# A change to a kernel

A Trainium2 kernel in Tile. Each change is traced through the code before it is run; then its result is given, and at the end why.

## The inputs

From the reference program:

~~~python
D_MODEL = 2048
BATCH = 1
SEQ = 512
DEPTH = 2
N_MIXERS = 2
N_ATTN_LAYERS = (DEPTH + 1) // 2
N_RWKV_LAYERS = DEPTH // 2
N_VRES_LAYERS = max(N_RWKV_LAYERS - 1, 0)
DA_HEAD_DIM = 128
DA_VALUE_DIM = 2 * DA_HEAD_DIM
DA_HEADS = D_MODEL // DA_VALUE_DIM
DA_WIDTH = DA_HEADS * DA_VALUE_DIM
DA_IN_COLS = 4 * DA_WIDTH
ROPE_THETA = 10000.0
Q_BLOCK = 128
RW_HEAD_DIM = 64
RW_HEADS = D_MODEL // RW_HEAD_DIM
RW_WIDTH = RW_HEADS * RW_HEAD_DIM
DECAY_RANK = max(32, int(round(1.8 * D_MODEL ** 0.5 / 32)) * 32)
ICLR_RANK = max(32, int(round(1.8 * D_MODEL ** 0.5 / 32)) * 32)
VRES_RANK = max(32, int(round(1.3 * D_MODEL ** 0.5 / 32)) * 32)
RW_IN_COLS = 4 * RW_WIDTH + DECAY_RANK + ICLR_RANK
RW_SPLITS = [RW_WIDTH, 2 * RW_WIDTH, 3 * RW_WIDTH, 4 * RW_WIDTH, 4 * RW_WIDTH + DECAY_RANK]
GN_EPS = 64e-5
NORM_EPS = 1e-6
kernel_name = "hybrid_diffattn_rwkv7_interleaved"
F32 = jnp.float32
~~~

The reference program's inputs, by name, type and shape:

~~~text
x: float32 [1, 512, 2048]
positions: int32 [1, 512]
norm_w: float32 [2, 2048]
da_w_in: float32 [1, 2048, 8192]
da_q_gain: float32 [1, 128]
da_k_gain: float32 [1, 128]
da_lam_q1: float32 [1, 128]
da_lam_k1: float32 [1, 128]
da_lam_q2: float32 [1, 128]
da_lam_k2: float32 [1, 128]
da_subln_w: float32 [1, 256]
da_w_out: float32 [1, 2048, 2048]
rw_w_in: float32 [1, 2048, 8384]
rw_mu: float32 [1, 8384]
rw_w0: float32 [1, 2048]
rw_decay_up: float32 [1, 96, 2048]
rw_a0: float32 [1, 2048]
rw_iclr_up: float32 [1, 96, 2048]
rw_k_k: float32 [1, 2048]
rw_k_a: float32 [1, 2048]
rw_r_k: float32 [1, 32, 64]
rw_gn_w: float32 [1, 2048]
rw_gn_b: float32 [1, 2048]
rw_w_out: float32 [1, 2048, 2048]
rw_vres_down: float32 [0, 2048, 64]
rw_vres_mu: float32 [0, 64]
rw_v0: float32 [0, 2048]
rw_vres_up: float32 [0, 64, 2048]
~~~

## The kernel

This version passes the check below. Parts that the changes do not touch are left out, as marked.

~~~python
import math
from contextlib import ExitStack
import numpy as np
import concourse.bacc as _bacc
import concourse.bass as bass
import concourse.tile as tile
from concourse import mybir
from concourse._compat import with_exitstack
from concourse.bass_utils import run_bass_kernel_spmd
from concourse.masks import make_identity
F32 = mybir.dt.float32
F32R = mybir.dt.float32r
# ... lines 13 to 19 left out
P = 128
D = 2048
T = 512
KT = D // P
NT = T // P
NH = 8
# ... lines 26 to 30 left out
AHEAD, SCAN, SOLVE = 2000, 5000, 4000
# ... lines 32 to 51 left out
def load_w(g, raw, block, k0, ks, queue=None):
    with g.tc.issue_after(g.last) if g.last and not queue else ExitStack():
        ld = (queue or g.nc.sync).dma_start(out=raw[:, ks, :], in_=block[:, k0 + ks.start : k0 + ks.stop, :])
    g.last = ld.ins if g.last and not queue else g.last
# ... lines 56 to 62 left out
def split_w(g, block, kg, cols, k0, raw=None):
    nc = g.nc
    held = raw is not None and block is not None
    if raw is None:
        raw = g.wraw.tile([P, kg, cols], F32, name="wraw", tag="wraw")
        load_w(g, raw, block, k0, slice(0, kg))
    n = kg // 2
    his, los = [], []
    for k in range(0, kg, n):
        hi = g.wh.tile([P, n, cols], F32R, name="wh", tag="wh")
        lo = g.wl.tile([P, n, cols], F32R, name="wl", tag="wl")
        with ExitStack() as after:
            if held and k0 + k < 4:
                for ins in g.made[k0 + k - 1] if k0 + k else [g.made_prm]:
                    after.enter_context(g.tc.issue_after(ins))
            nc.scalar.copy(hi[:], raw[:, k : k + n])
            g.split = nc.vector.tensor_sub(lo[:], raw[:, k : k + n], hi[:].bitcast(F32)).ins
        his.append(hi)
        los.append(lo)
    return Halves(his, n), Halves(los, n)
# ... lines 83 to 88 left out
class Chain:
    def __init__(self, g, steps, delay=0, at=0, rank=SCAN):
        self.steps, self.wait, self.at, self.rank = steps, delay, at, rank
        g.chains.append(self)
    def step(self, g):
        with g.tc.high_priority(offset=self.rank):
# ... lines 95 to 99 left out
        if self.wait is None:
            g.chains.remove(self)
    def finish(self, g):
        while self.wait is not None:
            with g.tc.issue_after(g.m.ins):
                self.step(g)
class Solve:
# ... lines 107 to 110 left out
    def step(self, g, m=None):
        g.at = m
        with g.tc.high_priority(offset=SOLVE):
            self.wait = next(self.steps, None)
        if self.wait is None:
            g.solve = None
    def finish(self, g):
        while self.wait is not None:
            self.step(g)
# ... lines 120 to 132 left out
def unit_tok(g, aH, aL, block, cols, npp=NT, more=None, late=True):
# ... lines 134 to 136 left out
    KG = 1024 // cols
    m = None
    for k0 in range(0, KT, KG):
        raw, fine = g.first.pop(0) if g.first else (None, False)
# ... lines 141 to 157 left out
    for r0, n, ap in pieces:
# ... lines 159 to 163 left out
    ps = g.ps.tile([P, 512], F32, name="prp", tag="pa", bufs=2)
# ... lines 165 to 198 left out
    for i, nm in enumerate(("da_q_gain", "da_k_gain")):
# ... lines 200 to 258 left out
        with g.tc.high_priority(offset=AHEAD):
# ... lines 260 to 294 left out
def attention(g, h, qkT, qkL, sq, vg, gap, rows=None, yT=None):
    nc, w = g.nc, g.work
    V, VL, G = vg.V, vg.VL, vg.G
    blocks = [Ctx() for _ in range(NT)]
    def scores(t):
        b, N = blocks[t], (t + 1) * P
# ... lines 301 to 304 left out
        for c in range(2):
# ... lines 306 to 314 left out
            nc.scalar.activation(p_[:, :N], s[:, :N], AF.Exp, bias=nb[:, c : c + 1],
                                 scale=sq[:, t, c : c + 1], accum_out=sm[:, c : c + 1])
# ... lines 317 to 323 left out
    def turn(t):
        b, N = blocks[t], (t + 1) * P
# ... lines 326 to 328 left out
        b.at = w.tile([P, 512], F32R, name="at", tag="at", bufs=1)
# ... lines 330 to 378 left out
    g.rowsplit = b.ins
    return hh, hl
class Feed:
    def __init__(self, g, src, n, home, ring=8, first=(6, 4)):
        self.g, self.src, self.n, self.home, self.ring, self.raw, self.rows = g, src, n, home, ring, [], []
        self.load(first[0])
        self.split(first[1])
    def load(self, upto):
        for k in range(len(self.raw), min(upto, self.n)):
            self.raw.append(self.home(k))
            self.g.nc.sync.dma_start(out=self.raw[k], in_=self.src[k * P : (k + 1) * P, :])
# ... lines 390 to 402 left out
        self.pairs, self.i = pairs, i
    def __getitem__(self, k):
        return self.pairs[k][self.i]
KP = 8
GROUPS = ((0, 2), (2, 2), (4, 2), (6, 2))
LOW = {"BKT": 2, "VS": 2, "AR": 3, "BK": 1, "LT": 1, "SX": 3}
QH, VH = 0, 1
class Seven:
# ... lines 411 to 427 left out
        with self.g.tc.high_priority(offset=0):
            self.form_sums(i)
    def form_sums(self, i):
        g, k0 = self.g, GROUPS[i][0]
# ... lines 432 to 450 left out
    def fetch(self, raw, k0, half, h, add=False):
        n = raw.shape[1]
        src = self.win[h, half, :, k0 : k0 + n, :]
        with self.ahead:
            if add:
                self.g.nc.gpsimd.dma_start(out=raw, in_=src, accum_op=ALU.add)
            else:
                self.g.nc.sync.dma_start(out=raw, in_=src)
    @property
    def ahead(self):
        return self.g.tc.high_priority(offset=AHEAD)
    def raw(self, n, k0, half, h):
        with self.ahead:
            raw = self.g.wraw.tile([P, n, 512], F32, name="wraw", tag="wraw")[:]
        self.fetch(raw, k0, half, h)
        return [raw]
# ... lines 467 to 469 left out
    def split(self, raws):
        g, out = self.g, []
        with self.ahead:
            for raw in raws:
                for k in range(raw.shape[1]):
                    hi = g.wh.tile([P, 512], F32R, name="wh", tag="wh")
                    lo = g.wl.tile([P, 512], F32R, name="wl", tag="wl")
                    g.nc.scalar.copy(hi[:], raw[:, k])
                    g.nc.vector.tensor_sub(lo[:], raw[:, k], hi[:].bitcast(F32))
                    out.append((hi, lo))
# ... lines 480 to 484 left out
    def product(self, out, lhs, raw, then=None, first=True, end=True):
        for k, n in GROUPS:
            raws = raw(k, n)
            for i, w in enumerate(self.split(raws)):
                for t in range(2):
                    mm3(self.g.nc, out[t][:], *lhs(k + i, t), w[0][:], w[1][:], first and k + i == 0,
                        end and k + i == KP - 1, self.g, True)
            if then:
                then(k, n, raws)
    def copy(self, out, ps):
        with self.g.tc.high_priority(offset=SCAN):
            for o, x in zip(out, ps):
                self.g.nc.scalar.copy(o[:], x[:])
    def take(self, out, x, y, op=ALU.add):
        with self.g.tc.high_priority(offset=SCAN):
            for o, a, b in zip(out, x, y):
                self.g.nc.vector.tensor_tensor(out=o[:], in0=a[:], in1=b[:], op=op)
    def queries(self, q, last):
# ... lines 503 to 506 left out
        with self.g.tc.high_priority(offset=SCAN):
            norm_qk(self.g, q)
        self.turning = Chain(self.g, keys(self.g, q, qkT, 9), 1, self.g.ticks + (42 if last else 34))
        return qkT
    def first_rows(self):
        g = self.g
        pairs = [g.low.tile([P, 2, T], F32, name="yr", tag=t, bufs=LOW[t]) for t in ("LT", "SX", "SX", "SX")]
        g.feed = Feed(g, g.yd, KT - 2, lambda k: pairs[k // 2][:, k % 2] if k < KP else g.spare(k), 6, (KP, 0))
    def head(self, h):
        g, A, B, U, W, T = self.g, self.A, self.B, self.U, self.W, self.T
        q, q01, q23, held = QK(g, 0), [], [], []
        def tile_of(k, n):
            return [T[:, k : k + n]]
        def grow(k0, half):
            def then(k, n, raws):
                self.fetch(T[:, k : k + n], k0 + k, half, h, True)
            return then
        def renew(k, n, raws):
            if h + 1 < NH:
                self.fetch(T[:, k : k + n], KP + k, QH, h + 1)
        def keep(k, n):
            if k + n < KP:
                held.append(self.raw(n, k, VH, h))
            else:
                q23.extend(q.more(2))
                held.append([x[:, None, :] for x in q23])
                for i, x in enumerate(held[-1]):
                    self.fetch(x, k + i, VH, h)
            return held[-1]
        def widen(k, n, raws):
            for i, x in enumerate(raws):
# ... lines 538 to 540 left out
        P3 = self.rows(KP, 0), lambda k, n: self.raw(n, KP + k, VH, h)
        P4 = self.form("S2"), tile_of, grow(KP, VH)
        P5 = self.rows(KP, 1), tile_of, renew
        P6 = self.form("S1"), lambda k, n: held[k // 2]
        P7 = self.form("S4"), tile_of, grow(0, QH)
        sub = ALU.subtract
        if h == 1:
# ... lines 548 to 550 left out
            self.copy(U, A)
            self.product(A, *P1)
            q01.extend(q.more(2))
            self.copy(q01, B)
            self.take(q01, q01, U, sub)
            self.product(B, *P4)
            self.copy(W, A)
            self.take(W, W, U)
            self.product(A, *P6)
            self.take(q01, q01, B, sub)
            self.take(W, W, B)
            A, B = B, A
        else:
            self.product(B, *P7)
            self.product(A, *P2, end=False)
            q01.extend(q.more(2))
            self.copy(q01, B)
            self.product(B, *P1)
            self.copy(U, A)
            if h == NH - 1:
                self.first_rows()
                P4 = P4[0], P4[1], lambda k, n, raws: [grow(KP, VH)(k, n, raws), g.feed.split(k + n)]
            self.product(A, *P4, first=False)
            self.copy(W, B)
            self.product(B, *P6)
            self.take(q01, q01, A, sub)
            self.take(W, W, A)
        self.product(A, *P5)
        self.take(q01, q01, B)
        self.take(q23, B, W, sub)
# ... lines 581 to 583 left out
        self.take(W, W, A)
        for c in [c for c in g.chains if c is not self.turning]:
            c.finish(g)
        vg = VG(g)
        self.take(U, U, B)
        with g.tc.high_priority(offset=AHEAD if h == NH - 1 else 0):
            for t, x in ((2, W[0]), (3, W[1]), (0, U[0]), (1, U[1])):
                vg.convert(g, t, x)
        self.A, self.B = B, A
        return qkT + (q.sq, vg)
NS = 6
KG = 2
FIRST = {0: 8, 1: 0}
PLAIN = (6, 14)
# ... lines 598 to 609 stand in the diff
        for i, homes in enumerate(self.homes):
# ... lines 611 to 617 stand in the diff
                pool, t, m = tags[0]
                both = pool.tile([P, 2, n, 256], F32R, name="f" + nm, tag=t, bufs=m)
                at = [both[:, 0], both[:, 1]]
            else:
                at = [x[0].tile([P, n, 256], F32R, name="f" + nm, tag=x[1], bufs=x[2])[:] if type(x) is tuple else x
                      for x in tags]
            out = []
            for x in range(KG // n):
                hi, lo, v = at[2 * x], at[2 * x + 1], o[:, x * n : (x + 1) * n]
                nc.scalar.copy(hi, v)
                nc.vector.tensor_sub(lo, v, hi.bitcast(F32))
                out += [(hi[:, k], lo[:, k]) for k in range(n)]
            self.at[nm][i] = out
def add_w(g, raw, w, k0, c):
    g.nc.gpsimd.dma_start(out=raw, in_=w[c // 512, :, k0 : k0 + KG, :], accum_op=ALU.add)
class Blocks:
    def __init__(self, g, w, load, rows, sums, c0, x, acc, Ts, banks, done):
        self.g, self.w, self.load, self.rows, self.sums, self.banks, self.done = g, w, load, rows, sums, banks, done
        self.c1, self.c2, self.x, self.acc, self.Ts = c0, c0 + 512, x, acc, Ts
    def products(self, out, lhs, wt, first, end):
        for k in range(KG):
            for t in range(2):
                aH, aL = lhs(k, t)
                mm3(self.g.nc, out[t][:], aH, aL, wt[0][:, k, :], wt[1][:, k, :], first and k == 0,
                    end and k == KG - 1, self.g, True)
    def block(self, k0, t0):
        return lambda k, t: [x[:, t0 + t * P : t0 + (t + 1) * P] for x in self.rows[k0 + k]]
    def prod(self, out, i, form, raw, first=False, end=False):
        wt = split_w(self.g, None, KG, 512, 0, raw)
        if form in PLACES:
            t, kb = PLACES[form]
            lhs = self.block(FIRST[kb] + i * KG, t * 256)
        else:
# ... lines 651 to 667 stand in the diff
                self.g.nc.vector.tensor_tensor(out=a, in0=a, in1=b[:], op=op)
    def first11(self, i):
        if not i:
            self.X = self.banks(0)
        load_w(self.g, self.Ts[i], self.w[self.c1 // 512], FIRST[0] + i * KG, slice(0, KG))
        self.prod(self.X, i, "11", self.Ts[i], i == 0, i == NS // KG - 1)
        add_w(self.g, self.Ts[i], self.w, FIRST[0] + i * KG, self.c2)
        if i == NS // KG - 1:
            self.take("11", self.X)
    def first12(self, i, bank):
        if not i:
            self.y = self.banks(bank)
        if i < NS // KG:
# ... lines 681 to 719 stand in the diff
        self.done("22")
        self.take("21", X)
        z = self.banks(2)
        for i in range(N):
            if i == last and begin:
                begin(g.m)
# ... lines 726 to 742 stand in the diff
        one.first11(i)
# ... lines 744 to 761 stand in the diff
def flat(t):
    n = "abc"[: len(t.shape) - 1]
    n = " ".join(n)
    return t[:].rearrange(f"p {n} -> p ({n})").rearrange("p (k c) -> p k c", k=KG)
def layer0(g, aps):
    nc, tc = g.nc, g.tc
    lx = ExitStack()
    g.lc = lx.enter_context(tc.tile_pool(name="lc0", bufs=1))
    with ExitStack() as cx:
        tmpc = cx.enter_context(tc.tile_pool(name="tmpc", bufs=1))
# ... lines 772 to 775 left out
        def load_x(xt, cs, at):
            with tc.issue_after(g.last) if g.last else ExitStack():
                g.last = nc.sync.dma_start(
                    out=xt[:, :, at], in_=aps["x"][0, :, cs].rearrange("(t p) c -> p t c", p=P)).ins
        def load_first(k0, ks, queue=None):
            return load_w(g, g.first[k0 // 2][0], aps["da_w_in"][0, 0], k0, ks, queue)
        warm = g.ps.tile([P, 512], F32, name="warm", tag="pa", bufs=2)
        def warm_up(n, m=None):
            for _ in range(n):
                with tc.issue_after(m) if m else ExitStack():
                    m = nc.tensor.matmul(warm[:, :P], g.ident[:], g.ident[:], start=True, stop=True).ins
            return m
        with tc.high_priority(offset=AHEAD):
            xs += [xp.tile([P, NT, 512], F32, name=f"x{cb}") for cb in range(4)]
            g.first += [(g.wraw.tile([P, 2, 512], F32, name="wraw", tag="wraw"), i == 0) for i in range(3)]
# ... lines 791 to 795 left out
            on = g.const.tile([P, 1], F32, name="on")
            nc.vector.memset(on[:], 0.0)
            g.on = on
            with tc.issue_after(first):
                nc.scalar.copy(on[:], on[:])
# ... lines 801 to 809 left out
        g.last = None
        g.hH, g.hL, g.made = [], [], []
        def more(n, m):
            for k in range(len(g.hH), min(n, KT)):
                ps = g.ps.tile([P, 512], F32, name="xT", tag="pa", bufs=2)
                cb, c0 = k // 4, k % 4 * P
                for t in range(NT):
                    with tc.issue_after(m.ins if m else warmed):
                        last = nc.tensor.transpose(ps[:, t * P : (t + 1) * P], xs[cb][:, t, c0 : c0 + P], g.ident[:])
                if k == 0:
                    warm_up(7, last.ins)
                with tc.high_priority(offset=AHEAD):
                    g.made.append(make_h(g, ps, k))
        qk0 = unit_tok(g, g.hH, g.hL, aps["da_w_in"][0, 0], 512, more=more)
        sc = g.tmpc.tile([P, NT, 4], F32, name="ssc")
        for cb in range(4):
            for t in range(NT):
                junk = xp.tile([P, 512], F32, name="junkx", tag="junkx")
                with tc.issue_after(g.made[min(4 * cb + 4 + t, KT - 1)][0]):
                    nc.scalar.activation(junk[:], xs[cb][:, t, :], AF.Square, accum_out=sc[:, t, cb : cb + 1])
        nc.vector.reduce_sum(ss[:], sc[:], AX.X)
        nc.vector.tensor_scalar(ss[:], ss[:], 1.0 / D, EPS, ALU.mult, ALU.add)
# ... lines 832 to 835 left out
        with tc.issue_after(g.made[9][0]), tc.issue_after(g.made[9][1]):
# ... lines 837 to 840 left out
        with tc.issue_after(g.made[9][1]):
# ... lines 842 to 846 left out
    with ExitStack() as cx:
        g.work = cx.enter_context(tc.tile_pool(name="work", bufs=2))
# ... lines 849 to 853 left out
        for c in list(g.chains):
            c.finish(g)
        out = VG(g)
        with tc.high_priority(offset=AHEAD):
            for t in range(NT):
                out.convert(g, t, vg[t])
        before = qkT + (q.sq, out)
# ... lines 861 to 867 left out
        Tt = g.work.tile([P, KP, 512], F32, name="Tt", tag="T", bufs=1)
        g.spare = lambda k: Tt[:, (0, 1, 2, 3, 6, 7)[k % 6]]
        feed, rows = g.feed, g.feed.rows
        ch = Chain(g, attention(g, NH - 1, *before, 20, rows, Tt[:, 4:6]), 8)
        g.ssx = g.const.tile([P, NT, 4], F32, name="ssx")
        g.hH, g.hL, xs = [], [], []
        def new_x(cb):
# ... lines 875 to 877 left out
            elif cb == 2:
                xq = Tokens([w.tile([P, 512], F32, name="xq", tag="t1", bufs=4) for _ in range(NT)])
            else:
                both = [w.tile([P, 2, 512], F32, name="xq", tag=t, bufs=1) for t in ("VL", "V")]
                xq = Tokens([x[:, i] for x in both for i in range(2)])
            xs.append(xq)
        def store_x(cb, t):
            xr = xs[cb][:, t, :]
            junk = g.ps.tile([P, 512], F32, name="junkx", tag="pb")
            with tc.high_priority(offset=SCAN):
                nc.scalar.activation(junk[:], xr, AF.Square, accum_out=g.ssx[:, t, cb : cb + 1])
            nc.scalar.dma_start(out=g.xd[t * P : (t + 1) * P, cb * 512 : cb * 512 + 512], in_=xr)
        one = lambda *tags: [(g.const if t[:2] == "dd" else g.low if t in LOW else g.work, t, LOW.get(t, 1))
                             for t in tags]
        homes = ({"S1": one("dd0H", "dd0L"), "S2": one("BKT"), "S4": one("BKT"), "S3": one("VS")},
                 {"S1": one("VS"), "S2": one("AR"), "S4": one("AR"), "S3": one("G")},
                 {"S1": one("BK"), "S2": one("LT"), "S4": one("dd1H", "dd1L"), "S3": one("p0", "p1")})
# ... lines 895 to 901 stand in the diff
            def done(nm):
                for i in range(2):
                    store_x(c0 + PLACES[nm][1], 2 * PLACES[nm][0] + i)
            return done
        def banks(i):
# ... lines 907 to 913 stand in the diff
            nc.vector.tensor_scalar(xs[cb][:, t, :], xs[cb][:, t, :], rs[:, t : t + 1], None, ALU.mult)
        def normalise(half):
            with tc.high_priority(offset=SOLVE):
                nc.vector.reduce_sum(ss[:, half], g.ssx[:, half], AX.X)
                nc.vector.tensor_scalar(ss[:, half], ss[:, half], 1.0 / D, EPS, ALU.mult, ALU.add)
                rsqrt(g, rs[:, half], ss[:, half], 2, "r4")
                if half.start == 0:
                    for t in range(2):
                        scale(0, t)
        def more_h(n, m):
            for k in range(len(g.hH), min(n, KT)):
                xq, c0 = xs[k // 4], k % 4 * P
                ps = g.ps.tile([P, 512], F32, name="xT", tag="pa", bufs=2)
                for t in range(NT):
                    if c0 == 0 and t >= 2:
                        scale(k // 4, t)
                    with tc.issue_after(m.ins) if m else ExitStack():
                        nc.tensor.transpose(ps[:, t * P : (t + 1) * P], xq[:, t, c0 : c0 + P], g.ident[:])
                with tc.high_priority(offset=AHEAD):
                    make_h(g, ps, KT + k)
        def half_h(k, half, m, bank=(g.ps, "pa", 2)):
            ps = bank[0].tile([P, 512], F32, name="xT", tag=bank[1], bufs=bank[2])
            for i in range(2):
                xq, c0 = xs[(k + i) // 4], (k + i) % 4 * P
                for t in range(2):
                    tt, at = 2 * half + t, (2 * i + t) * P
                    if c0 == 0 and half:
                        scale((k + i) // 4, tt)
                    with tc.issue_after(m.ins) if m else ExitStack():
                        nc.tensor.transpose(ps[:, at : at + P], xq[:, tt, c0 : c0 + P], g.ident[:])
            for i in range(2):
                with tc.high_priority(offset=AHEAD):
                    make_h(g, ps[:, 256 * i : 256 * i + 256], KT + k + i, k + i, half)
        def begin(m):
            normalise(slice(0, 2))
            for k in (0, 2):
                half_h(k, 0, m, (g.pp, "pp", 4))
            for cb in range(1, 4):
                for t in range(2):
                    scale(cb, t)
# ... lines 954 to 960 stand in the diff
        def products(k, wt, s, m):
            for c in range(2):
                wh, wl = [x[:, k % 4, c * RK : (c + 1) * RK] for x in wt]
                m = mm3(nc, pts[c][:RK, s], wh, wl, g.hH[k][:, s], g.hL[k][:, s],
                        k == 0 and s.start == 0, k == KT - 1, g, True)
            return m
        m, wts = g.m, []
        turns = [(k, half) for half in range(2) for k in range(0, KT // 2, 2)]
        for i, (k, half) in enumerate(turns):
            if 0 < i < len(turns) - 1:
# ... lines 971 to 973 left out
            if half == 0 and k % 4 == 0:
                wts.append(split_w(g, lora, 4, 2 * RK, k))
            for kk in (k, k + 1):
                m = products(kk, wts[kk // 4], slice(256 * half, 256 * half + 256), m)
        for k in range(KT // 2, KT):
            if k % 4 == 0:
                wts.append(split_w(g, lora, 4, 2 * RK, k))
# ... lines 981 to 983 left out
        for i in range(2):
# ... lines 985 to 987 left out
            g.dwda.append(split_act(g, m[:RK, :], g.const, f"dd{i}"))
    lx.close()
def make_h(g, ps, col, k=None, half=None):
    nc = g.nc
    if not half:
        g.hH.append(g.hp.tile([P, T], F32R, name="hH", tag="hH"))
        g.hL.append(g.hp.tile([P, T], F32R, name="hL", tag="hL"))
    s = slice(0, T) if half is None else slice(256 * half, 256 * half + 256)
    hh, hl = [x[-1 if k is None else k][:, s] for x in (g.hH, g.hL)]
    w = g.prm_a[:, col : col + 1]
    m = nc.scalar.activation(hh, ps[:], AF.Copy, scale=w)
    d = nc.vector.scalar_tensor_tensor(hl, ps[:], w, hh.bitcast(F32), ALU.mult, ALU.subtract)
    return m.ins, d.ins
def split_act(g, src, pool, tag):
    nc = g.nc
    hh = pool.tile(list(src.shape), F32R, name="sH" + tag, tag=tag + "H", bufs=1)
    hl = pool.tile(list(src.shape), F32R, name="sL" + tag, tag=tag + "L", bufs=1)
    nc.scalar.copy(hh[:], src)
    nc.vector.tensor_sub(hl[:], src, hh[:].bitcast(F32))
    return hh, hl
def unit_chan(g, block, cols, step=P, more=None, behind=(), pts=None):
    nc = g.nc
    n = cols // step
    pts = pts or [g.pp.tile([P, 512], F32, name="pp", tag="pp") for _ in range(n)]
    KG = 8 if cols == P else 4
    m = None
    for k0 in range(0, KT, KG):
        wh, wl = split_w(g, block, KG, cols, k0)
# ... lines 1016 to 1027 left out
def shift_mix(g, ps, rows, mu, omu, tag, bufs=2):
    nc, w = g.nc, g.work
    o_ = w.tile([P, T], F32, name="mix" + tag, tag=tag, bufs=bufs) if tag else g.ys.pop(0)
    nc.scalar.activation(o_[:rows, :], ps[:rows, :], AF.Copy, scale=omu)
    nc.vector.scalar_tensor_tensor(o_[:rows, 1:], ps[:rows, 0 : T - 1], mu, o_[:rows, 1:], ALU.mult, ALU.add)
    return o_
C = 64
NC_ = T // C
HALF = 32
# ... lines 1037 to 1040 left out
def rwkv_consts(g, aps):
# ... lines 1042 to 1045 left out
    pbs = [(16 * i, 16, r16(r)) for i, r in enumerate(rows)]
# ... lines 1047 to 1055 left out
    ps = g.ps.tile([P, 512], F32, name="pt", tag="pa", bufs=2)
# ... lines 1057 to 1061 left out
    nc.vector.tensor_scalar(g.omu[:], g.mu[:], -1.0, 1.0, ALU.mult, ALU.add)
    nc.vector.tensor_scalar(g.omut[:], g.mut[:], -1.0, 1.0, ALU.mult, ALU.add)
    g.prm = {}
    for nm, i, a, b in (("hw0", 0, 0.5, 0.0), ("ha0", 1, 0.5, 0.0), ("kk", 2, 1.0, 0.0), ("nkk", 2, -1.0, 0.0),
# ... lines 1066 to 1068 left out
        nc.vector.tensor_scalar(o[:], pb[:, 16 * i : 16 * i + 16], a, b, ALU.mult, ALU.add)
        g.prm[nm] = o
        yield 1
    for nm, first, second in (("bk_s0", "hkk", "hka"), ("bk_b0", "hkk", "omka"),
                              ("bk_s1", "hka", "hkk"), ("bk_b1", "omka", "hkk")):
# ... lines 1074 to 1078 left out
def rwkv_masks(g):
# ... lines 1080 to 1083 left out
    g.TT = [c.tile([P, NC_, 2, C], F32, name=f"TT{i}") for i in range(2)]
    for TT in g.TT:
        nc.gpsimd.memset(TT[:], 0.0)
# ... lines 1087 to 1096 left out
    bones = g.work.tile([P, P], F32, name="bones", tag="X", bufs=1)
# ... lines 1098 to 1103 left out
class Pair:
    done, now, scale = False, False, None
# ... lines 1106 to 1112 left out
def soon(g, pieces=None):
# ... lines 1114 to 1116 left out
def stage1(g, j, k, up):
# ... lines 1118 to 1120 left out
    ch = lambda ap: ap.rearrange("p (c t) -> p c t", c=NC_)
    th = []
    for i, nm in enumerate(("hw0", "ha0")):
        (uH, uL), (xH, xL) = up, g.dwda[i]
        ps = g.ps.tile([P, 512], F32, name="pt", tag="pb", bufs=2)
# ... lines 1126 to 1136 left out
    p.BK = g.low.tile([P, NC_, 2, C], F32, name="BK", tag="BK", bufs=1)
# ... lines 1138 to 1155 left out
    def scales():
        for i in range(2):
            nc.scalar.activation(p.BK[:, :, i, :], ch(tha[:]), AF.Identity, bias=col(f"bk_b{i}"),
                                 scale=col(f"bk_s{i}"))
# ... lines 1160 to 1178 left out
def gram(g, j, p):
    nc, w, BK = g.nc, g.work, p.BK
# ... lines 1181 to 1190 left out
    with g.tc.high_priority(offset=AHEAD):
# ... lines 1192 to 1209 left out
    ps = g.ps.tile([P, 512], F32, name="pt", tag="pb", bufs=2)
# ... lines 1211 to 1234 left out
    ps = g.ps.tile([P, 512], F32, name="pt", tag="pb", bufs=2)
# ... lines 1236 to 1243 left out
def t_solve(g, j, p):
# ... lines 1245 to 1247 left out
    LT = g.low.tile([P, HALF, HALF], F32, name="LT", tag="LT", bufs=1)
# ... lines 1249 to 1283 left out
def t_first(g, j, p):
    nc, w = g.nc, g.work
    p.solve.finish(g)
    p.X = w.tile([P, NC_, HALF], F32, name="X", tag="X", bufs=1)
    p.px = px = g.ps.tile([P, 512], F32, name="px", tag="pd", bufs=1)
    N = NC_ * HALF
# ... lines 1290 to 1293 left out
    for _, _, _, hi in BLOCKS:
        nc.scalar.copy(p.X[hi], px[hi, :N].rearrange("p (c s) -> p c s", c=NC_))
    for h, b0, _, _ in BLOCKS:
        r_ = slice(b0, b0 + C)
        nc.scalar.copy(p.G[r_, :, 0, h, :], p.AR[r_, :, 0, :])
def t_second(g, j, p):
    nc, TT, px = g.nc, g.TT[j % 2], p.px
    N = NC_ * HALF
# ... lines 1302 to 1305 left out
    for h, b0, lo, _ in BLOCKS:
# ... lines 1307 to 1311 left out
    ps = g.ps.tile([P, 512], F32, name="pt", tag="pd", bufs=1)
# ... lines 1313 to 1320 left out
    p.VS = g.low.tile([P, NC_, 2, C], F32, name="VS", tag="VS", bufs=2)
    ps = g.ps.tile([P, 512], F32, name="pt", tag="pd", bufs=1)
# ... lines 1323 to 1335 left out
def gated(g, j, p, gt, last=False):
# ... lines 1337 to 1352 left out
def scan_pair(g, j, p, gap, gap_s, others):
    nc, w, VS = g.nc, g.work, p.VS
    both = lambda ap: ap.rearrange("p h n -> p (h n)")
# ... lines 1356 to 1358 left out
    for c in range(NC_):
# ... lines 1360 to 1383 left out
        for h, r_ in HEADS:
            s_ = sm[r_, o + h * C : o + h * C + C]
            if c:
                g.state = nc.vector.scalar_tensor_tensor(VS[r_, c + 1, h, :], s_, p.gam[r_, c : c + 1], Sg[r_, :],
                                                         ALU.mult, ALU.add)
# ... lines 1389 to 1395 left out
    with g.tc.high_priority(offset=AHEAD):
        normal(g, p)
def outputs(g, j, p):
    nc = g.nc
    p.Y = [g.ps.tile([P, 512], F32, name="Y", tag="pc", bufs=2) for _ in range(2)]
    place = lambda h, c: p.Y[h][c % 2 * C : c % 2 * C + C, c // 2 * C : c // 2 * C + C]
    for c in range(NC_):
        for h, _ in HEADS:
# ... lines 1404 to 1409 left out
def centre(g, p):
# ... lines 1411 to 1413 left out
    for h in range(2):
        yg = Y[h][:, : NT * C].rearrange("p (t n) -> p t n", t=NT)
        nc.vector.reduce_sum(s1[:, :, h], yg, AX.X)
        nc.vector.tensor_scalar(s1[:, :, h], s1[:, :, h], 1.0 / C, None, ALU.mult)
        nc.vector.tensor_sub(p.yc[:, h::2, :], yg, s1[:, :, h : h + 1].to_broadcast([P, NT, C]))
def normal(g, p):
    nc, w, yc = g.nc, g.work, p.yc
    NG = 2 * NT
    sq = g.low.tile([P, NG, C], F32, name="ysq", tag="LT", bufs=1)
    nc.scalar.activation(sq[:], yc[:], AF.Square)
    var = g.small.tile([P, NG], F32, name="var", tag="var")
    nc.vector.reduce_sum(var[:], sq[:], AX.X)
    nc.vector.tensor_scalar(var[:], var[:], 1.0 / C, GN_EPS, ALU.mult, ALU.add)
    rs = g.small.tile([P, NG], F32, name="rsg", tag="rsg")
    rsqrt(g, rs[:], var[:], NG, "r8")
    def scale():
        nc.vector.tensor_mul(yc[:], yc[:], rs[:, :, None].to_broadcast([P, NG, C]))
    p.scale = scale
    if p.now:
        p.scale()
def finish_y(g, j, p):
    p.done = True
    nc, yc = g.nc, p.yc
    ps = g.ps.tile([P, 512], F32, name="pt", tag="pd", bufs=1)
# ... lines 1438 to 1440 left out
    nc.vector.scalar_tensor_tensor(p.y[:], ps[:], g.prm["hgw"][:, j : j + 1], p.y[:], ALU.mult, ALU.add)
def layer1(g, aps):
    nc, tc = g.nc, g.tc
    with ExitStack() as cx:
        g.lc = cx.enter_context(tc.tile_pool(name="lc1", bufs=1))
        g.work = cx.enter_context(tc.tile_pool(name="work1", bufs=2))
        rwkv_masks(g)
        w = g.work
        g.ys = [w.tile([P, T], F32, name="y", tag="y", bufs=4) for _ in range(4)]
        pairs = []
        def proj(i, j, **k):
            return unit_chan(g, aps["rw_w_in"][i, j], P, **k)[0]
        def begin(j, turns=()):
            c0 = j * P
            u = g.wraw.tile([RK, 2, P], F32, name="upw", tag="wraw")
# ... lines 1456 to 1458 left out
            pairs.append(stage1(g, j, shift_mix(g, proj(1, j, behind=turns), P, *mus(g, 1, j), "k", 1),
                                up))
        def receptances(j):
            def piece(f, i, p):
                def follow(m):
                    with tc.high_priority(offset=SCAN), tc.issue_after(m.ins):
                        f(g, i, p)
                return follow
            behind = [(39 if j == 1 else 39, lambda m: norms(g, j, pairs[j], m))]
            if j:
                behind += [(27 if j > 1 else 45, lambda m: [mask_gram(g, pairs[j - 1], h, m) for h in range(2)]),
                           (18 if j == 1 else 12, piece(t_first, j - 1, pairs[j - 1])),
                           (39 if j == 1 else 33, piece(t_second, j - 1, pairs[j - 1]))]
            return shift_mix(g, proj(0, j, behind=behind), P, *mus(g, 0, j), "r", 1)
        begin(0)
        r = receptances(0)
        for j in range(D // P):
            p = pairs[j]
            if j:
                others = [(1, lambda p=p: turn_keys(g, p, 0)), (2, lambda p=p: turn_keys(g, p, 4)),
                          (4, lambda p=p: turn_values(g, p))]
                if j > 1:
                    others.append((5 if j + 1 < D // P else 3, lambda i=j - 2: finish_y(g, i, pairs[i])))
                gaps = (6, 7) if j == 1 else (7, 8) if j < D // P - 1 else (5, 6)
                chain(g, j - 1, pairs[j - 1], 3 if j > 1 else 22, *gaps, others)
            ar = stage2(g, j, r, p)
            for q in pairs[j - 2 : j - 1] if j > 1 else ():
                q.now = True
                if q.scale:
                    with tc.issue_after(ar.ins):
                        q.scale()
            p.now = j + 2 >= D // P
            def behind(m, j=j, p=p):
                if j > 1:
                    pairs[j - 2].chain.finish(g)
                with tc.issue_after(m.ins):
# ... lines 1495 to 1497 left out
            if j + 1 == D // P:
                hooks.append((39, lambda m, p=p: [mask_gram(g, p, h, m) for h in range(2)]))
# ... lines 1500 to 1504 left out
            if j + 1 < D // P:
                begin(j + 1, turns)
            def finished(m, i=j - LAG):
                with tc.issue_after(m.ins):
                    gated(g, i, pairs[i], held)
                g.ys.extend((held, pairs[i].y))
            if j:
                gps = proj(3, j - 1, behind=[(36, finished)] if j >= LAG else ())
                held = gate(g, j - 1, gps, None)
# ... lines 1514 to 1516 left out
        gts = [held, gate(g, j, proj(3, j), "E")]
        feed = Feed(g, g.yd2, KT - 2, lambda k: w.tile([P, T], F32, name="yr", bufs=1, tag=(
            "r", "k", "th0", "th1", "l", "f", "xH", "xL")[k % 8])[:])
        rows = feed.rows
        def all_rows(n, m):
            feed(n, m)
            q = pairs[j - 1]
            if n >= 10 and not q.done:
                q.chain.finish(g)
                with tc.issue_after(m.ins):
                    finish_y(g, j - 1, q)
                    gated(g, j - 1, q, gts[0], True)
        def last_rows(m):
            rows.append(split_row(g, gts[0][:]))
            p.chain.finish(g)
            finish_y(g, j, p)
            gated(g, j, p, gts[1], True)
            rows.append(split_row(g, gts[1][:]))
        one = lambda *tags: [(g.low if t in LOW else w, t, {"y": 4}.get(t, LOW.get(t, 1))) for t in tags]
# ... lines 1536 to 1546 stand in the diff
                if nm not in acc:
                    t = early if nm == "11" else "AR"
                    acc[nm] = g.low.tile([P, 2, 512], F32, name="acc", tag=t, bufs=3)
                return [acc[nm][:, i, :] for i in range(2)]
            def done(nm):
                t, c = PLACES[nm]
                for i, a in enumerate(acc_of(nm)):
                    r0, c1 = (2 * t + i) * P, c0 + 512 * c
                    nc.scalar.dma_start(out=aps["out"][r0 : r0 + P, c1 : c1 + 512], in_=a)
            return acc_of, done
        def banks(i):
# ... lines 1558 to 1570 stand in the diff
    g.nc, g.tc = nc, tc
    g.last, g.first, g.ticks = None, [], 0
    g.chains, g.later, g.soon, g.late, g.state, g.solve = [], [], [], [], None, None
    g.hp = ctx.enter_context(tc.tile_pool(name="hp", bufs=16))
    g.wh = ctx.enter_context(tc.tile_pool(name="whp", bufs=4))
    g.wl = ctx.enter_context(tc.tile_pool(name="wlp", bufs=4))
    g.low = ctx.enter_context(tc.tile_pool(name="low", bufs=1))
    g.const = ctx.enter_context(tc.tile_pool(name="const", bufs=1))
    g.wraw = ctx.enter_context(tc.tile_pool(name="wrawp", bufs=3))
    g.small = ctx.enter_context(tc.tile_pool(name="small", bufs=3))
    dr = ctx.enter_context(tc.tile_pool(name="dr", bufs=1, space=DRAM))
    g.yd = dr.tile([D, T], F32, name="yd")
    g.yd2 = dr.tile([D, T], F32, name="yd2")
# ... lines 1584 to 1587 left out
    for n, layer in ((4, layer0), (2, layer1)):
        with tc.tile_pool(name="pp", bufs=n, space=PSUM) as g.pp, \
                tc.tile_pool(name="ps", bufs=1, space=PSUM) as g.ps:
            layer(g, aps)
_INS = ["x", "positions", "norm_w", "da_w_in", "da_q_gain", "da_k_gain", "da_lam_q1", "da_lam_k1", "da_lam_q2",
        "da_lam_k2", "da_subln_w", "da_w_out", "rw_w_in", "rw_mu", "rw_w0", "rw_decay_up", "rw_a0", "rw_iclr_up",
        "rw_k_k", "rw_k_a", "rw_r_k", "rw_gn_w", "rw_gn_b", "rw_w_out"]
ORDERS = {1: (1, 0, 2), 2: (2, 1, 0, 3), 3: (2, 3, 1, 0, 4), 4: (4, 2, 1, 0, 3, 5)}
def kernel(**inputs):
    nc = _bacc.Bacc("TRN2", target_bir_lowering=False, num_devices=1, dynamic_dma_scratch_size=1024)
    arrays, aps = {}, {}
# ... lines 1599 to 1604 left out
    for n in ("da_w_out", "rw_w_out"):
# ... lines 1606 to 1610 left out
        aps[n] = nc.dram_tensor(f"in_{n}_dram", a.shape, mybir.dt.from_np(a.dtype), kind="ExternalInput").ap()
# ... lines 1612 to 1616 left out
~~~

## The check

Each version is built for the chip and then run in the instruction-level simulator with its race detector on. The run must end, and the outputs must be finite and agree with the reference within bounds. A version can fail by a data race, a semaphore race, a deadlock, NaN or inf, wrong values, a read of memory that it has not written, or a refusal by the build. The simulator fills memory that was never written with NaN and refuses most reads of bytes that still belong to an earlier tile. Tile gives a tile its slot at its first write; tiles of one tag take their slots in the order in which the code first writes them, while other ready work may be reordered; a deadlock over slots is found when the kernel is built.

## Change 1, to the kernel above

~~~diff
--- before.py
+++ after.py
@@ -598,12 +598,13 @@
 PLACES = {"11": (0, 0), "12": (0, 1), "21": (1, 0), "22": (1, 1)}
 class Forms:
     def __init__(self, g, src, raws, homes):
-        self.g, self.src, self.raws, self.homes = g, src, raws, homes
+        self.g, self.src, self.raws, self.homes = g, src, list(raws), homes
         self.at = {nm: [None] * len(homes) for nm in ("S1", "S2", "S3", "S4")}
     def load(self, i):
+        self.raws[i] = self.raws[i]()
         for r, kb in zip(self.raws[i], (0, 1)):
             k0 = FIRST[kb] + i * KG
-            self.g.nc.gpsimd.dma_start(
+            self.g.nc.sync.dma_start(
                 out=r, in_=self.src[k0 * P : (k0 + KG) * P, :].rearrange("(k p) t -> p k t", p=P))
     def make(self, nm):
         nc = self.g.nc
@@ -611,7 +612,8 @@
             (a, b), (c, d) = [(r[:, :, 0:256], r[:, :, 256:512]) for r in self.raws[i]]
             o, x, y, op = {"S1": (d, b, d, ALU.subtract), "S2": (d, d, a, ALU.subtract),
                            "S4": (c, c, d, ALU.add), "S3": (b, a, b, ALU.subtract)}[nm]
-            nc.vector.tensor_tensor(out=o, in0=x, in1=y, op=op)
+            with self.g.tc.issue_after(self.g.rowsplit):
+                nc.vector.tensor_tensor(out=o, in0=x, in1=y, op=op)
             tags = homes[nm]
             n = KG if len(tags) < 2 * KG else 1
             if len(tags) == 1:
@@ -651,17 +653,15 @@
             lhs = lambda k, t: [x[:, t * P : (t + 1) * P] for x in self.sums.at[form][i][k]]
         self.products(out, lhs, wt, first, end)
     def plain(self, k0, c, *outs):
-        wt = split_w(self.g, None, KG, 512, 0, self.load(k0, c))
+        wt = split_w(self.g, None, KG, 512, 0, self.load(k0, c, (k0, c) == (PLAIN[1], self.c2)))
         for out, t0, first, end in outs:
             self.products(out, self.block(k0, t0), wt, first, end)
-    def copy(self, nm, ps, sign=1.0):
-        nc, (t, c) = self.g.nc, PLACES[nm]
-        with self.g.tc.high_priority(offset=SCAN):
-            for i in range(2):
-                nc.scalar.activation(self.acc(nm)[i], ps[i][:], AF.Copy, scale=sign)
+    def want(self, *names):
+        for nm in names:
+            t, c = PLACES[nm]
+            for i, a in enumerate(self.acc(nm)):
                 r0 = (2 * t + i) * P
-                nc.gpsimd.dma_start(out=self.acc(nm)[i], accum_op=ALU.add,
-                                    in_=self.x[r0 : r0 + P, self.c1 + c * 512 : self.c2 + c * 512])
+                self.g.nc.sync.dma_start(out=a, in_=self.x[r0 : r0 + P, self.c1 + c * 512 : self.c2 + c * 512])
     def take(self, nm, ps, op=ALU.add):
         with self.g.tc.high_priority(offset=SCAN):
             for a, b in zip(self.acc(nm), ps):
@@ -681,39 +681,40 @@
             self.prod(self.y, i, "12", self.load(FIRST[1] + i * KG, self.c1), i == 0)
         else:
             self.plain(PLAIN[0], self.c1, (self.y, 0, False, True))
-            self.copy("11", self.y)
     def rest(self, begin=None, then=lambda nm: None):
         g, w, c1, c2, Ts, X = self.g, self.w, self.c1, self.c2, self.Ts, self.X
         N = NS // KG
         last = N - 1
         y, z = self.banks(1), self.banks(2)
         self.plain(PLAIN[0], c1, (z, 256, True, False))
+        self.want("21", "22")
         self.plain(PLAIN[1], c1, (y, 0, True, True), (z, 256, False, True))
         self.take("11", y)
         self.done("11")
-        self.copy("21", z)
+        self.take("21", z)
         then("S2")
         y, z = self.banks(1), self.banks(2)
         for i in range(N):
             self.prod(y, i, "S1", Ts[i], i == 0, i == last)
             add_w(g, Ts[i], w, FIRST[1] + i * KG, c2)
-        self.copy("22", y)
+        self.take("22", y)
         then("S4")
-        for n, k0 in enumerate(PLAIN):
-            self.plain(k0, c2, (z, 256, n == 0, n == 1), (y, 0, False, False))
-        self.take("22", z)
+        self.plain(PLAIN[0], c2, (z, 256, True, False), (y, 0, False, False))
+        self.want("12")
         for i in range(N):
             self.prod(X, i, "S2", Ts[i], end=i == last)
             add_w(g, Ts[i], w, FIRST[1] + i * KG, c1)
-        self.copy("12", X, -1.0)
+        self.take("12", X, ALU.subtract)
         then("S3")
         b22 = []
         for i in range(N):
             b22.append(self.load(FIRST[1] + i * KG, c2)[:])
-            self.prod(y, i, "S4", b22[i], end=i == last)
+            self.prod(y, i, "S4", b22[i])
             add_w(g, b22[i], w, FIRST[0] + i * KG, c2)
+        self.plain(PLAIN[1], c2, (z, 256, False, True), (y, 0, False, True))
         self.take("12", y)
         self.done("12")
+        self.take("22", z)
         for i in range(N):
             self.prod(X, i, "S3", b22[i], end=i == last)
         self.take("22", X, ALU.subtract)
@@ -726,17 +727,20 @@
             self.prod(z, i, "22", Ts[i], i == 0, i == last)
         self.take("21", z)
         self.done("21")
-def outputs_of(g, one, two, feed, finish, begin=None):
+def outputs_of(g, one, two, feed, finish, soon, begin=None):
     def pace(n):
         feed(4 + n // 2, g.m)
     N, s = NS // KG, 0
     for i in range(N + 1):
-        for x, (b, bank) in enumerate(((two, 0), (one, 1))):
+        for b, bank in ((one, 1), (two, 0)):
             pace(s)
+            if i == N - 1 and b is two:
+                b.want("11")
             b.first12(i, bank)
             s += KG
-        if i == 1:
+        if i == 1 and soon:
             one.sums.load(0)
+    two.take("11", two.y)
     for i in range(N):
         pace(s)
         pace(s + 1)
@@ -744,18 +748,20 @@
         s += KG
         if i:
             one.sums.load(i)
+        else:
+            one.want("11")
+            one.take("11", one.y)
     finish(g.m)
+    if not soon:
+        one.sums.load(0)
     one.sums.make("S1")
     one.rest(then=one.sums.make)
     for i in range(N):
         two.first11(i)
     two.rest(begin)
-def loader(g, w, homes):
-    homes = list(homes)
-    def load(k0, c):
-        homes.append(homes.pop(0))
-        pool, tag, bufs = homes[-1]
-        raw = pool.tile([P, KG, 512], F32, name="wraw", tag=tag, bufs=bufs)
+def loader(g, w, spare):
+    def load(k0, c, held=False):
+        raw = spare() if held else g.wraw.tile([P, KG, 512], F32, name="wraw", tag="wraw")
         load_w(g, raw, w[c // 512], k0, slice(0, KG))
         return raw
     return load
@@ -895,7 +901,8 @@
         for cb in range(4):
             new_x(cb)
         sx = [g.low.tile([P, KG, 512], F32, name="frow", tag="SX", bufs=LOW["SX"])[:] for _ in range(3)]
-        sums = Forms(g, g.yd, ((sx[0], sx[1]), (sx[2], Tt[:, 6:8]), (Tt[:, 0:2], Tt[:, 2:4])), homes)
+        raws = ((sx[0], sx[1]), (sx[2], Tt[:, 6:8]), (Tt[:, 0:2], Tt[:, 2:4]))
+        sums = Forms(g, g.yd, [lambda r=r: r for r in raws], homes)
         def acc_of(c0):
             return lambda nm: [xs[c0 + PLACES[nm][1]][:, 2 * PLACES[nm][0] + i, :] for i in range(2)]
         def done_of(c0):
@@ -907,7 +914,7 @@
             if i < 2:
                 return [g.pp.tile([P, 512], F32, name="pp", tag="pp") for _ in range(2)]
             return [g.ps.tile([P, 512], F32, name="z", tag="pa", bufs=2) for _ in range(2)]
-        load = loader(g, aps["da_w_out"], ((g.wraw, "wraw", 3),))
+        load = loader(g, aps["da_w_out"], lambda: Tt[:, 4:6])
         rs = g.work.tile([P, NT], F32, name="rs1", tag="al", bufs=1)
         ss = g.work.tile([P, NT], F32, name="ss1", tag="yT", bufs=1)
         def scale(cb, t):
@@ -954,7 +961,7 @@
         T2 = g.low.tile([P, KG, 512], F32, name="T2", tag="AR", bufs=LOW["AR"])[:]
         pairs = [Blocks(g, aps["da_w_out"], load, rows, sums, 512 * c, aps["x"][0], acc_of(c),
                         [flat(g.C), flat(g.S), T2], banks, done_of(c)) for c in (0, 2)]
-        outputs_of(g, *pairs, feed, lambda m: ch.finish(g), begin)
+        outputs_of(g, *pairs, feed, lambda m: ch.finish(g), True, begin)
         normalise(slice(2, 4))
         pts = [g.ps.tile([P, 512], F32, name="lora", tag=tag) for tag in ("pb", "pc")]
         lora = aps["rw_lora"]
@@ -1536,11 +1543,12 @@
         homes = ({"S1": one("BKT"), "S2": one("BKT"), "S4": one("l", "f"), "S3": one("y", "y")},
                  {"S1": one("VS"), "S2": one("VS"), "S4": one("xH", "xL"), "S3": one("y", "y")},
                  {"S1": one("th0", "th1"), "S2": one("r", "k"), "S4": one("E", "thg"), "S3": one("yc", "v")})
-        frow = [[g.low.tile([P, KG, 512], F32, name="frow", tag=t, bufs=1)[:] for t in ("LT", "BK")]]
-        for _ in range(2):
+        def narrow():
+            return [g.low.tile([P, KG, 512], F32, name="frow", tag=t, bufs=1)[:] for t in ("LT", "BK")]
+        def wide():
             both = w.tile([P, 2, KG, 512], F32, name="frow", tag="G1", bufs=2)
-            frow.append([both[:, i] for i in range(2)])
-        sums = Forms(g, g.yd2, frow, homes)
+            return [both[:, i] for i in range(2)]
+        sums = Forms(g, g.yd2, (narrow, wide, wide), homes)
         def sides(c0, early):
             acc = {}
             def acc_of(nm):
@@ -1558,13 +1566,13 @@
             if i == 0:
                 return [g.pp.tile([P, 512], F32, name="pp", tag="pp") for _ in range(2)]
             return [g.ps.tile([P, 512], F32, name="pt", tag=("pb", "pc")[i - 1], bufs=2) for _ in range(2)]
-        Ts = [flat(x) for x in g.TT] + [g.low.tile([P, KG, 512], F32, name="T2", tag="SX", bufs=3)[:]]
-        load = loader(g, aps["rw_w_out"], ((g.wraw, "wraw", 3),))
+        Ts = [flat(g.TT[0]), g.low.tile([P, KG, 512], F32, name="T2", tag="SX", bufs=3)[:], flat(g.TT[1])]
+        load = loader(g, aps["rw_w_out"], lambda: g.low.tile([P, KG, 512], F32, name="wraw", tag="SX", bufs=3))
         two = []
         for c0 in (0, 1024):
             acc_of, done = sides(c0, "SX")
             two.append(Blocks(g, aps["rw_w_out"], load, rows, sums, c0, g.xd, acc_of, Ts, banks, done))
-        outputs_of(g, *two, all_rows, last_rows)
+        outputs_of(g, *two, all_rows, last_rows, False)
 @with_exitstack
 def body(ctx, tc, nc, aps):
     g = Ctx()
~~~

### Trace

1. Hunks in diff order.
 - `Forms`: raws become callables resolved in `load`; the row load moves from gpsimd to sync; `make` wraps its `tensor_tensor` in `issue_after(g.rowsplit)`.
 - `plain`: passes a `held` flag for `(PLAIN[1], c2)`.
 - `copy` (ScalarE write, then accumulating DMA of x) becomes `want` (plain DMA of x into acc) plus `take`.
 - `first12`/`rest`: copies become takes; the c2 plain with k0=14 moves after S4.
 - `outputs_of`: order is one then two; wants and takes are placed; `soon` is added.
 - `loader`: spare buffer, `Tt[:, 4:6]` in layer 0, an SX tile in layer 1.
 - Layer 1: lazy `narrow`/`wide`; Ts becomes TT[0], SX tile, TT[1].

2. Are `raws` resolved before `make` reads them? N = 6//2 = 3. Layer 0 (`soon` True) calls load(0) at i==1, then load(1) and load(2) in the second loop. Layer 1 calls load(1), load(2), then load(0) after `finish(g.m)`. All precede `one.sums.make("S1")`, and `load` runs once per i. The lambda binds `r=r`. `narrow` and `wide` return two APs, as `zip` and the unpacking in `make` need. The load has no cast (yd and yd2 are F32) and no accumulation, so sync is legal for it; casts and accumulates need GpSimd by the Trainium skill's DMA page.

3. Does `g.rowsplit` exist? It is set by `g.rowsplit = b.ins` at the end of `split_row`, which the attention generator calls for its rows. `finish` (`ch.finish`) ends the last attention generator before `make`. In layer 1 the name refers to an earlier instruction too, so, slot waits apart, an edge to it cannot close a cycle. The definition of `b` is left out; the assignment itself stood in the passing code.

4. Algebra of the accumulators.
 - "11": was y + x, then + X and + y; now x, + y, + X, + y.
 - "21": x + z, later + X and + z.
 - "22": x + y(S1), later + z, − X.
 - "12": was −X + x; now `take("12", X, ALU.subtract)` gives a − b = x − X, then + y.
 Every acc is wanted before its first take: two.want("11") at i=2, two.take after the loop; one.want("11") immediately before one.take; "21","22" at the start of `rest`; "12" before the S2 take. Nothing overwrites an accumulator later. The want DMA and the take meet on the same tile, so they are ordered by Tile.

5. PSUM groups in `rest`. y: S1 with start at i=0, end at i=2; take; then k0=6 plain without start, S4 without end, k0=14 plain with end. The sum before `take("12", y)` has the same terms as before. z: k0=6 start, k0=14 end, then `take("22", z)`. That is the same product set, and the reads precede the next `z = self.banks(2)`, whose two slots are thus released. The read of y in mid-sum is synchronised; the Trainium skill's PSUM page allows it. X: "11", S2, S3 is unchanged.

6. Banks in `outputs_of`, layer 1: one.y = banks(1) = two "pb", two.y = banks(0) = two "pp" of 2. one.first11(0) asks banks(0) again: both pp slots are held by two.y until `two.take("11", two.y)`, which now stands before the second loop. It needs only two.want("11") and the finished group. In layer 0 the pp tag has 4: one.y 2, two.y 2, then X needs 2. two.take releases two; if X were instead given one.y's slots, one.take would wait only for its want and its matmuls, and X would follow. No cycle.

7. wraw, 3 slots. In the S4 loop b22 holds all three until S3 and beyond. The moved `plain(PLAIN[1], c2)` would want a fourth while b22[0] cannot be released before it. `(k0, c) == (PLAIN[1], self.c2)` is (14, c2) exactly there, so `spare()` serves it. In layer 0 that is `Tt[:, 4:6]`, shape [P,2,512]. It is attention's yT, finished in code before `rest`, and disjoint from the columns 0-3, 6, 7 of the row raws. `load_w` and `split_w` slice it like Ts.

8. SX in layer 1, 3 slots. First-write order: two.acc11 (i=2, first loop), one.acc11 (after first11(0)), T2 (first11(1)), held of one, held of two. The first three fill the tag. Held of one comes after one's `done("11")`, whose output DMA is acc11's last read: a slot frees. Held of two comes after held of one has been split and after two's `done("11")`. No wait points forward.

9. Could pair 15's scan still hold SX tiles, with chain steps issued behind a matmul that needs T2? T2 is now one trip earlier. Lines of the scan are left out. A bound comes from the old layout: load(0) wrote frow into "LT" (bufs=1) at i==1, live until S3 is made, and `normal` writes its "ysq" in LT too. Had `normal` of pair 15 come later in code than that write, the old build would have deadlocked, since S3 needs rows 14 and 15, which need `normal`. If so, the scan ended in code by i==1, and two.want at i=2 comes after it. Swapping one and two does not change the tick count.

10. Ts order: TT[1] belongs to odd pairs (15), and its overwrite moves from i=1 to i=2: later, hence safer. TT[0] stays at i=0. `flat` gives [P,2,512] for both. Narrow LT and BK tiles now come after finish, again easier on those tags.

11. AR in layer 1, 3 slots: one's 21, 22, 12; two's 21 and 22 at two.rest, two's 12 later. "12" of one is done early, "22" and "21" at the end of one.rest, all before two.rest in code. two.want("22") may wait on the sync queue, but one's products need only loads that the code writes earlier. No cycle.

12. Layer 0 accs: two's "11" is xs[2] tokens 0,1, two of the four "t1" slots, now taken at i=2 instead of at the end of i=3. Could the last attention still need more than two t1 slots then? Its t1 uses are left out, as are the tags of xs[0] and xs[1]. The printed lines show no conflict. "22" of two goes into the V tile after `finish`, so attention's reads of V are already in the code.

13. Row feeding: pace gives feed(4), feed(5), ... by s alone; one at i=0 reads rows 0,1, and i=3 reads 6,7 after feed(10). first11 reads rows 8 to 13. Rows 14,15 are read only after finish. The source rows of load(2), 12-13 and 4-5, are in DRAM tiles with tracked writers. `want` in layer 1 reads g.xd, which the old accumulating DMA read at the same slices.

14. Space and legality: no new tag or larger tile is added. `take` reads one PSUM input and one SBUF input, which VectorE allows. `outputs_of` gets `soon` in both calls in the right position.

15. Weighing: no certain fault was found. The riskiest new access is the extra weight buffer for (14, c2) while b22 fills wraw; it closes with `raw = spare() if held else ...`, together with `done("11")` releasing the SX slot. What remains is the earlier claim on t1 slots and the unseen tags of xs[0] and xs[1], which could only show as a slot deadlock. The forecast is a pass.

Verdict before the run: it passes the check (chance of passing: 82 in 100).

### Result

The version passed the check.

## Why change 1 passed

A near version deadlocked:

~~~text
DeadlockException: Deadlock detected!
Tile wraw_9206 (needed by I-9207, InstDMACopy from kernel.py::54) is waiting for a slot of tag 'wraw' (without tag= or offset=, a tile's tag is its name) of pool 'wrawp' (bufs=3); all of that tag's slots are held by wraw_9137, wraw_9160, wraw_9183.
Tile VS_10830 (needed by I-11148, InstMemset from kernel.py::1368) is waiting for a slot of tag 'VS' (without tag= or offset=, a tile's tag is its name) of pool 'low' (bufs=2); all of that tag's slots are held by fS1_8848, fS3_9125.
If the tiles on a line above must be live at the same time, raise bufs= for their tag or give some of them another tag.
  line 1624, in kernel: with tile.TileContext(nc) as tc:
~~~

From that version to this one:

~~~diff
--- before.py
+++ after.py
@@ -654,5 +654,5 @@
         self.products(out, lhs, wt, first, end)
     def plain(self, k0, c, *outs):
-        wt = split_w(self.g, None, KG, 512, 0, self.load(k0, c))
+        wt = split_w(self.g, None, KG, 512, 0, self.load(k0, c, (k0, c) == (PLAIN[1], self.c2)))
         for out, t0, first, end in outs:
             self.products(out, self.block(k0, t0), wt, first, end)
@@ -760,10 +760,7 @@
         two.first11(i)
     two.rest(begin)
-def loader(g, w, homes):
-    homes = list(homes)
-    def load(k0, c):
-        homes.append(homes.pop(0))
-        pool, tag, bufs = homes[-1]
-        raw = pool.tile([P, KG, 512], F32, name="wraw", tag=tag, bufs=bufs)
+def loader(g, w, spare):
+    def load(k0, c, held=False):
+        raw = spare() if held else g.wraw.tile([P, KG, 512], F32, name="wraw", tag="wraw")
         load_w(g, raw, w[c // 512], k0, slice(0, KG))
         return raw
@@ -918,5 +915,5 @@
                 return [g.pp.tile([P, 512], F32, name="pp", tag="pp") for _ in range(2)]
             return [g.ps.tile([P, 512], F32, name="z", tag="pa", bufs=2) for _ in range(2)]
-        load = loader(g, aps["da_w_out"], ((g.wraw, "wraw", 3),))
+        load = loader(g, aps["da_w_out"], lambda: Tt[:, 4:6])
         rs = g.work.tile([P, NT], F32, name="rs1", tag="al", bufs=1)
         ss = g.work.tile([P, NT], F32, name="ss1", tag="yT", bufs=1)
@@ -1571,5 +1568,5 @@
             return [g.ps.tile([P, 512], F32, name="pt", tag=("pb", "pc")[i - 1], bufs=2) for _ in range(2)]
         Ts = [flat(g.TT[0]), g.low.tile([P, KG, 512], F32, name="T2", tag="SX", bufs=3)[:], flat(g.TT[1])]
-        load = loader(g, aps["rw_w_out"], ((g.wraw, "wraw", 3),))
+        load = loader(g, aps["rw_w_out"], lambda: g.low.tile([P, KG, 512], F32, name="wraw", tag="SX", bufs=3))
         two = []
         for c0 in (0, 1024):
~~~

The change moves `self.plain(PLAIN[1], c2, ...)` from before the S2 loop to behind the S4 loop, which takes three `wraw` tiles: `b22.append(self.load(FIRST[1] + i * KG, c2)[:])` runs for N = 3. Those tiles stay live, because `self.prod(X, i, "S3", b22[i], end=i == last)` reads them after `self.plain(PLAIN[1], c2, ...)`. The pool has `bufs=3`, so a fourth `wraw` there can never get a slot: `split_w` writes its `wh` and `wl` tiles before those of the S3 splits, and tiles of one tag are first written in code order, while its slot needs an S3 split to have read its `b22` tile.

The near version took that fourth tile from the pool. Its message says `wraw_9206` waits while `wraw_9137`, `wraw_9160` and `wraw_9183` hold every slot, likely the three `b22` tiles. The VS line, held by `fS1_8848` and `fS3_9125`, is likely a consequence, since later work needing VS is stuck behind the same halt.

This version marks exactly that load with `(k0, c) == (PLAIN[1], self.c2)` and takes `spare()`. In layer 0 that is `Tt[:, 4:6]`, free after attention ends in `finish(g.m)` and apart from the row buffers in columns 0 to 3, 6 and 7. In layer 1 it is an SX tile, whose slot comes free after `self.done("11")`. The deciding rule, one slot per live tile of a tag, comes from the message and the pool's `bufs=3`.

On a chip. No chip run of this version is shown, and a pass in the simulator leaves that open.

The trace in hindsight. The forecast was right. Step 7 decided it: it counted the three `b22` tiles against three `wraw` slots and found `spare()` for the fourth load; step 8 closed the SX slots in layer 1. Step 9 rested on an inference: that the old build would have deadlocked on LT, "since S3 needs rows 14 and 15", is not established by the printed lines. Step 12 left open the attention's `t1` uses and the tags of `xs[0]` and `xs[1]`. The pass settles both as slot questions for this build. Step 3 noted that the definition of `b` is left out.

To carry over. When a load is moved behind a loop that keeps its tiles for a later loop, count the live tiles of that tag against `bufs`, and check that any substitute buffer is free at that point in each layer.
